# A change to a kernel

A Trainium2 kernel in raw Bass. Each change is traced through the code before it is run; then its result is given, and at the end why.

## The inputs

From the reference program:

~~~python
D_MODEL = 1024
BATCH = 1
SEQ = 512
DEPTH = 1
POOL_WIDTH = D_MODEL // 2
POOL_WINDOWS = (2, 4, 8, 16)
N_POOL_GROUPS = len(POOL_WINDOWS)
POOL_GROUP = POOL_WIDTH // N_POOL_GROUPS
HEAD_DIM = 64
N_HEADS = (D_MODEL // 2) // HEAD_DIM
N_KV = 2
HEADS_PER_KV = N_HEADS // N_KV
Q_WIDTH = N_HEADS * HEAD_DIM
KV_WIDTH = N_KV * HEAD_DIM
CMP_STRIDE = 16
CMP_BLOCK = 2 * CMP_STRIDE
CMP_HIDDEN = 4 * HEAD_DIM
SLC_BLOCK = 64
N_SELECT = 16
WINDOW = 512
Q_BLOCK = SLC_BLOCK
ALIBI_MAX = 8.0
MIX_SIZES = (POOL_WIDTH, Q_WIDTH, KV_WIDTH, KV_WIDTH, KV_WIDTH, KV_WIDTH, KV_WIDTH, KV_WIDTH, 3 * N_HEADS, 2 * D_MODEL)
MIX_IN = sum(MIX_SIZES)
V_SLOTS = (3, 5, 7)
D_FF = 2816
ALPHA = (2.0 * DEPTH) ** 0.25
BETA = (8.0 * DEPTH) ** -0.25
LN_EPS = 1e-5
NEG = -1e30
FORCE = 1e9
kernel_name = 'hybrid_pool_nsa_macaron_block'
~~~

The reference program's inputs, by name, type and shape:

~~~text
x: float32 [1, 512, 1024]
c: float32 [1, 1024]
ln_in_g: float32 [1024]
ln_in_b: float32 [1024]
w_ada: float32 [1, 1024, 9216]
b_ada: float32 [1, 9216]
ffn1_w_in: float32 [1, 1024, 5632]
ffn1_w_out: float32 [1, 2816, 1024]
ln1_g: float32 [1, 1024]
ln1_b: float32 [1, 1024]
w_mix_in: float32 [1, 1024, 3864]
pool_w: float32 [1, 4, 128, 128]
pool_scale: float32 [1, 512]
cmp_pos_k: float32 [1, 32, 64]
cmp_k_w1: float32 [1, 2048, 256]
cmp_k_w2: float32 [1, 256, 64]
cmp_pos_v: float32 [1, 32, 64]
cmp_v_w1: float32 [1, 2048, 256]
cmp_v_w2: float32 [1, 256, 64]
w_branch_a: float32 [1, 512, 1024]
w_branch_b: float32 [1, 512, 1024]
w_mix_out: float32 [1, 1024, 1024]
ln2_g: float32 [1, 1024]
ln2_b: float32 [1, 1024]
ffn2_w_in: float32 [1, 1024, 5632]
ffn2_w_out: float32 [1, 2816, 1024]
ln3_g: float32 [1, 1024]
ln3_b: float32 [1, 1024]
~~~

## The kernel

This version passes the check below. Parts that the changes do not touch are left out, as marked.

~~~python
import math
from contextlib import ExitStack
import numpy as np
import concourse.bass as bass
from concourse import mybir
F32 = mybir.dt.float32
F32R = mybir.dt.float32r
ALU = mybir.AluOpType
ACT = mybir.ActivationFunctionType
AX = mybir.AxisListType
P = 128
D = 1024
T = 512
KT = D // P
TT = T // P
F = 2816
FT = F // P
HEADS, HEAD = 8, 64
GROUPS = 2
HPG = HEADS // GROUPS
STRIDE = 16
N_CMP = T // STRIDE - 1
CROWS = 32 + N_CMP
CPAD = 32
HID_T = 2
PAIRS = 16
WINDOWS = (2, 4, 8, 16)
NEG = -1e30
EPS = 1e-5
ALPHA = 2.0 ** 0.25
GELU_A, GELU_B = math.sqrt(2.0 / math.pi), 0.044715
OUT_SPLIT = (8, 7, 7)
# ... lines 33 to 39 stand in the diff
B_BRANCH = B_MIX + len(MIX)
B_MIXOUT = B_BRANCH + 3 * KT
B_FFN2 = B_MIXOUT + KT
N_PANELS = B_FFN2 + IN_PANELS + OUT_PANELS
assert B_MIX % 4 == 0 and B_FFN2 % 4 == 0
C_BADA, C_LNG, C_LNB, C_PSCALE, C_C = 0, 72, 104, 136, 140
N_COLS = 148
# ... lines 47 to 61 stand in the diff
O_HLO = O_HHI + 4 * KT * T
O_RAW = O_HLO + 4 * KT * T
O_WHI = O_RAW + 2 * 4096
O_WLO = O_WHI + 4 * 4096
O_ADARAW = O_WLO + 4 * 4096
O_ACC = O_ADARAW + 3 * 2048
O_SCR = O_ACC + 3 * 4096
O_REGION = O_SCR + 4 * 2048
# ... lines 70 to 73 left out
def build(nc, xT, cols, ada_w, ada1, ffn_in, ffn_out, mix_w, pool_w, branch_w, mixout_w,
          w1, w2, pos, ident_in, dist_in, cbias_in, cmask_in, icnt_in, out):
    with ExitStack() as ctx:
        def at(name, shape, offset, dt=F32):
            return nc.alloc_sbuf_tensor_at(name, shape, dt, offset=offset)
        ctx.enter_context(nc.sbuf_tensor("whole", [P, 53200], F32))
# ... lines 80 to 85 left out
        ada_raw = at("ada_raw", [P, 3, 512], O_ADARAW)
# ... lines 87 to 89 left out
        act_hi = at("act_hi", [P, FT, T], O_REGION, F32R)
        act_lo = at("act_lo", [P, FT, T], O_REGION + FT * 2048, F32R)
        ada_first = [at(f"ada_first{k}", [P, KT, 2 * P], O_REGION + (8192 * k if k < 2 else 20480 + 8192 * k))
                     for k in range(KT)]
        R = O_REGION
        qT = at("qT", [P, 4, T], R)
        kT = at("kT", [P, 2, T], R + 8192)
        V = at("V", [P, 2, TT, P], R + 12288)
# ... lines 98 to 111 stand in the diff
        nmax = at("nmax", [P, 64], R + 56192)
        psumv = at("psumv", [P, 64], R + 56448)
        pscl = at("pscl", [P, 64], R + 56704)
        cst = at("cst", [P, 3, 32], R + 56960)
        pool_hi = at("pool_hi", [P, 4, T], R + 57344, F32R)
        pool_lo = at("pool_lo", [P, 4, T], R + 65536, F32R)
        o_hi = at("o_hi", [P, 4, T], R + 73728, F32R)
        o_lo = at("o_lo", [P, 4, T], R + 81920, F32R)
        w1k = at("w1k", [P, PAIRS, 256], R + 73728)
        mixed_hi = at("mixed_hi", [P, KT, T], R, F32R)
        mixed_lo = at("mixed_lo", [P, KT, T], R + 16384, F32R)
        tab = at("tab", [P, 2, 2, T], R + 32768)
        o = O_CONST
        ident = at("ident", [P, P], o)
        ones = at("ones", [P, P], o + 512)
        VC = at("VC", [P, P], o + 1024)
# ... lines 128 to 138 left out
        psum = ctx.enter_context(nc.psum_tensor("psum", [P, 8, T], F32))
        def bank(n, w=T):
            return psum[:, n, 0:w]
        def sem(name):
            return ctx.enter_context(nc.semaphore(name))
# ... lines 144 to 149 left out
        mixc_landed = sem("mixc_landed")
# ... lines 151 to 195 left out
        act_evac = sem("act_evac")
# ... lines 197 to 201 left out
        poolout_split = sem("poolout_split")
# ... lines 203 to 208 left out
        cmp_kv_taken = sem("cmp_kv_taken")
        gates_T = sem("gates_T")
        gates_taken = sem("gates_taken")
        cmp_scored = sem("cmp_scored")
        cmp_shifted = sem("cmp_shifted")
        cmp_exp = sem("cmp_exp")
        cmp_probs = sem("cmp_probs")
        cmp_PT = sem("cmp_PT")
        cmp_PT_taken = sem("cmp_PT_taken")
        v_turned = sem("v_turned")
        v_taken = sem("v_taken")
        bias_made = sem("bias_made")
# ... lines 221 to 226 stand in the diff
        turned_dve = sem("turned_dve")
        o_made = sem("o_made")
        o_hi_done = sem("o_hi_done")
        o_split = sem("o_split")
        br_tanh = sem("br_tanh")
        br_gated = sem("br_gated")
        br_mixed = sem("br_mixed")
        br_hi = sem("br_hi")
# ... lines 235 to 238 left out
        ADA_CHUNK = {1: 2, "mix": 5, 2: 8}
# ... lines 240 to 248 left out
        def _(sp):
            def panel(p, src, width=1024, slot=None):
                need(sp, split_done, p - 1)
                sp.dma_start(raw[:, slot, 0:width], src).then_inc(raw_landed[slot], 16)
            def ada_unit(phase, step, q):
                u = ADA_BASE[phase] + N_ADA[phase] * step + q
                need(sp, ada_used, u - (2 if N_ADA[phase] == 6 else 1))
                col = (ADA_CHUNK[phase] + q // 2) * 1024 + (q % 2) * 512
                sp.dma_start(ada_raw[:, q % 3, :], ada_w[step, :, col:col + 512]).then_inc(
                    ada_landed[q % 3], 16)
            def feed_forward(n):
# ... lines 260 to 278 left out
                with sp.Fori(0, 2) as it:
                    for m4 in range(4):
                        off = 0
# ... lines 282 to 287 left out
            for i in range(4):
                sp.dma_start(X[:, 2 * i:2 * i + 2, :], xT[:, 2 * i:2 * i + 2, :]).then_inc(
                    x_landed[i], 16)
            sp.dma_start(ada_first[0][:, :, :], ada1[0, :, :, :]).then_inc(ada0_landed[0], 16)
            for k in range(KT):
                for p in FIRST_LOADS[k]:
                    panel(p, ffn_in[0, p // 2, p % 2, :, :], slot=p % 2)
                if k:
                    sp.dma_start(ada_first[k][:, :, :], ada1[k, :, :, :]).then_inc(ada0_landed[k], 16)
            feed_forward(1)
            k8 = 0
            for i, name in enumerate(MIX):
                p = B_MIX + i
                if name == "poolw":
                    panel(p, pool_w[:, :], width=512, slot=p % 2)
                else:
                    panel(p, mix_w[k8, :, :], slot=p % 2)
                    k8 += 1
            def branch_panel(i):
                m, j = divmod(i, 3)
# ... lines 308 to 317 stand in the diff
                p = B_MIXOUT + m
                panel(p, mixout_w[m, :, :], slot=p % 2)
            feed_forward(2)
            for i, m in enumerate(LAST_ORDER):
                sp.wait_ge(x_scaled, 8 * 3 + i + 1)
                sp.dma_start(out[m, :, :], X[:, m, :]).then_inc(out_stored, 16)
            sp.wait_ge(out_stored, 16 * KT)
        @block.gpsimd
        def _(gp):
            gp.memset(ones[:, :], 1.0).then_inc(memset_done, 1)
            for m in range(1, KT):
                if m % 2 == 0 or m == 1:
                    gp.wait_ge(x_landed[m // 2], 16)
                need(gp, s_added, m - 1)
                a = X[:, 0, :] if m == 1 else scr[:, 0, :]
                gp.tensor_tensor(scr[:, 0, :], a, X[:, m, :], ALU.add).then_inc(s_added, 1)
            def split(p, slot):
                gp.wait_ge(split_hi, p + 1)
                gp.tensor_tensor(w_lo[:, slot, :], raw[:, slot % 2, :], w_hi[:, slot, :].bitcast(F32),
# ... lines 337 to 342 stand in the diff
                    for slot in range(4):
                        split(4 * it + slot, slot)
                for p in range(4 * tail, end):
# ... lines 346 to 354 stand in the diff
                        for p in FIRST_SPLITS[m]:
                            split(p, p % 4)
                    gp.wait_ge(h_hi_done, 8 * L + m + 1)
                    gp.tensor_tensor(h_lo[:, m, :], hbuf[:, m, :], h_hi[:, m, :].bitcast(F32),
                                     ALU.subtract).then_inc(h_split, 1)
            splits(start, N_PANELS)
            gp.wait_ge(z_done, 8 * 3)
            for m in range(POOL_NORM, KT):
                gp.wait_ge(rows_copied, 2 * 1 + 1)
                gp.tensor_tensor(X[:, m, :], X[:, m, :], scr[:, 2, :], ALU.mult).then_inc(pool_scaled, 1)
                gp.wait_ge(rows_copied, 2 * 1 + 2)
                gp.wait_ge(pool_scaled, m - POOL_NORM + 1)
                gp.tensor_tensor(X[:, m, :], X[:, m, :], scr[:, 3, :], ALU.subtract).then_inc(xhat_pool, 1)
        @block.tensor
        def _(pe):
            def product(o_, wslot, kk, xh, xl, first, last):
                ws = slice(kk * P, (kk + 1) * P)
# ... lines 372 to 397 left out
            def norm_stats(L):
# ... lines 399 to 404 left out
                for i in range(2):
                    pe.wait_ge(rows_made, 2 * L + i + 1)
                    pe.matmul(bank(6 + i), ones[:, :], scr[:, i, :], start=True, stop=True).then_inc(rows_ready, 1)
# ... lines 408 to 463 left out
            def k8_panel(name, h_wait=None):
                n = MIX8.index(name)
                b = n % 2
                if n in (2, 3):
                    pe.wait_ge(kv_blocks, 4 * (n - 1))
                if n > 3:
                    pe.wait_ge(act_evac, n - 3)
                p = pidx[name]
                panel_over_h(p, p % 4, b, h_wait)
# ... lines 473 to 475 left out
            pe.wait_ge(mixc_landed, 16 * 5)
# ... lines 477 to 496 left out
            for g in range(GROUPS):
                for kt in range(HID_T):
                    ins = pe.matmul(psum[0:31, 2, 64 + 64 * g:128 + 64 * g],
                                    hidden[:, 2 + kt, 32 * g:32 * g + N_CMP], w2s[:, 1, kt, :],
                                    start=(kt == 0), stop=(kt == 1))
            ins.then_inc(cmp_kv, 1)
            pe.wait_ge(act_evac, MIX8.index("gate") - 1)
            for t in range(TT):
                ins = pe.transpose(psum[:, 4, P * t:P * t + P], vT[:, 0, t * P:(t + 1) * P], ident[:, :])
            ins.then_inc(gates_T, 1)
            for name in ("q1", "q2", "q3"):
                k8_panel(name)
            pe.wait_ge(cmp_kv_taken, 2)
            pe.wait_ge(act_evac, MIX8.index("q3") - 1)
            for t in range(TT):
                for j in range(HPG):
                    col = ((t % 2) * HPG + j) * 2 * N_CMP
                    ins = pe.matmul(psum[:, 6 + t // 2, col:col + 2 * N_CMP], qT[:, j, t * P:(t + 1) * P],
                                    kcB[:, :], start=True, stop=True)
                if t % 2:
# ... lines 517 to 526 stand in the diff
                ins = product(bank(4 + g % 2), p % 4, g, pool_hi[:, g, :], pool_lo[:, g, :], True, True)
# ... lines 528 to 620 stand in the diff
            pe.wait_ge(br_mixed, KT - 1)
            pe.wait_ge(ada_used, ADA_BASE["mix"] + 8 * N_ADA["mix"])
            for m in range(KT):
                p = B_MIXOUT + m
                if m < 3:
                    turn_modulation(m, 2, 3 + m)
                if m >= 2:
                    pe.wait_ge(z_done, 8 + m - 1)
                pe.wait_ge(split_done, p + 1)
                for k in range(KT):
                    if m == 0:
                        pe.wait_ge(br_split, k + 1)
                    ins = product(bank(m % 2), p % 4, k, mixed_hi[:, k, :], mixed_lo[:, k, :],
# ... lines 634 to 639 left out
        def _(act):
            chain = [0]
            def link(ins):
                chain[0] += 1
                ins.then_inc(act_chain, 1)
                act.wait_ge(act_chain, chain[0])
            def split(p, slot, filled):
                act.wait_ge(raw_landed[slot % 2], 16 * filled)
                need(act, panels_used, p - 3)
                act.activation(w_hi[:, slot, :], raw[:, slot % 2, :], ACT.Copy).then_inc(split_hi, 1)
# ... lines 650 to 655 left out
            def wait_used(used):
                split_before(used)
                act.wait_ge(panels_used, used)
# ... lines 659 to 667 left out
            def norm(L):
                act.wait_ge(var_done, L + 1)
                act.activation(st[:, 4, :], st[:, 3, :], ACT.Sqrt).then_inc(std_done, 1)
                if L in (0, 3):
                    for i in range(2):
                        act.wait_ge(rows_ready, 2 * L + i + 1)
                        act.activation(scr[:, 2 + i, :], bank(6 + i), ACT.Copy).then_inc(rows_copied, 1)
                if L:
                    act.wait_ge(mod_ready, L + 1)
                if L < 3:
                    def make_h(m):
# ... lines 679 to 681 left out
                        act.activation(hbuf[:, m, :], X[:, m, :], ACT.Identity,
                                       bias=mod[:, 1, m:m + 1], scale=mod[:, 0, m:m + 1]).then_inc(h_made, 1)
                    if L:
                        make_h(0)
                    for m in range(KT):
# ... lines 687 to 694 left out
                        act.activation(h_hi[:, m, :], hbuf[:, m, :], ACT.Copy).then_inc(h_hi_done, 1)
# ... lines 696 to 699 left out
                for m in range(KT) if L < 3 else LAST_ORDER:
# ... lines 701 to 704 left out
                    act.activation(X[:, m, :], X[:, m, :], ACT.Identity,
                                   bias=mod[:, 3, m:m + 1], scale=mod[:, 2, m:m + 1]).then_inc(x_scaled, 1)
            def feed_forward(n):
                base, cb = in_base(n), chunk_base(n)
                def chunk(it, c2, b=None):
                    c = 2 * it + c2
                    if not (isinstance(c, int) and c == 0):
                        act.wait_ge(hidden_made, cb + c)
                        act.activation(act_hi[:, c - 1, :] if isinstance(c, int) else
                                       act_hi[:, bass.ds(c - 1, 1), :].rearrange("p o t -> p (o t)"),
                                       scr[:, 1 - c2, :], ACT.Copy).then_inc(act_hi_done, 1)
# ... lines 716 to 719 left out
                    act.activation(scr[:, c2, :], bank(2 * c2 if b is None else b), ACT.Tanh,
                                   scale=0.5).then_inc(tanh_done, 1)
# ... lines 722 to 739 left out
                act.activation(act_hi[:, FT - 1, :], scr[:, (FT - 1) % 2, :], ACT.Copy).then_inc(act_hi_done, 1)
            act.dma_start(colv[:, :], cols[:, :]).then_inc(cols_landed, 16)
            act.dma_start(ident[:, :], ident_in[:, :]).then_inc(const_landed, 16)
# ... lines 743 to 746 left out
            act.activation(cact[:, :], colv[:, C_C:C_C + 8], ACT.Tanh, scale=0.5).then_inc(c_tanh, 1)
# ... lines 748 to 757 left out
            act.wait_ge(panels_used, B_MIX)
            act.dma_start(w1k[:, :, :], w1[0, :, :, :]).then_inc(mixc_landed, 16)
            act.dma_start(w1v[:, :, :], w1[1, :, :, :]).then_inc(mixc_landed, 16)
            act.dma_start(cbias[:, :, :, :], cbias_in[:, :, :, :]).then_inc(mixc_landed, 16)
            act.dma_start(cmask[:, :, :], cmask_in[:, :, :]).then_inc(mixc_landed, 16)
            act.dma_start(dist[:, :], dist_in[:, :]).then_inc(mixc_landed, 16)
            norm(1)
            def taken(name):
                return B_MIX + MIX.index(name) + 1
            def k8_bank(name):
                return MIX8.index(name) % 2
            for g in range(4):
                wait_used(taken(f"u{g}"))
# ... lines 771 to 774 left out
                act.activation(pads[:, g % 2, 16:528], bank(k8_bank(f"u{g}")), ACT.Copy).then_inc(act_evac, 1)
                if g >= 1:
                    act.wait_ge(pool_delta, g + 1)
                    act.activation(pool_hi[:, g - 1, :], pads[:, 2 + (g - 1) % 2, 16:528],
                                   ACT.Copy).then_inc(pool_hi_done, 1)
            act.wait_ge(pool_delta, 5)
            act.activation(pool_hi[:, 3, :], pads[:, 3, 16:528], ACT.Copy).then_inc(pool_hi_done, 1)
            act.wait_ge(cmp_hidden, 1)
            hb = psum[0:CROWS, 2, :]
# ... lines 784 to 786 left out
            act.activation(sq, sq, ACT.Tanh, scale=GELU_A).then_inc(cmp_tanh, 1)
            wait_used(taken("gate"))
            act.activation(vT[:, 0, :], bank(k8_bank("gate")), ACT.Tanh, scale=0.5).then_inc(act_evac, 1)
            wait_used(taken("q0"))
            act.activation(qT[:, 0, :], bank(k8_bank("q0")), ACT.Copy, scale=HEAD ** -0.5).then_inc(act_evac, 1)
            for j in range(1, 4):
                wait_used(taken(f"q{j}"))
                act.activation(qT[:, j, :], bank(k8_bank(f"q{j}")), ACT.Copy, scale=HEAD ** -0.5).then_inc(act_evac, 1)
            act.wait_ge(cmp_shifted, 1)
            act.activation(Pc[:, :, :, 0:N_CMP], Pc[:, :, :, 0:N_CMP], ACT.Exp).then_inc(cmp_exp, 1)
# ... lines 797 to 837 stand in the diff
                    wait_used(B_BRANCH + 3 * m + q + 1)
# ... lines 839 to 844 stand in the diff
            for m in range(KT):
                split_before(B_MIXOUT + m + 1)
                square(2, m)
            norm(2)
            feed_forward(2)
            act.preload_act_table(ACT.Sqrt)
            for m in range(KT):
# ... lines 852 to 855 left out
        def _(dve):
            chain = [0]
            def link(ins):
                chain[0] += 1
                ins.then_inc(dve_chain, 1)
                dve.wait_ge(dve_chain, chain[0])
            def sums(L, m):
# ... lines 863 to 871 left out
                dve.tensor_tensor(scr[:, 0, :], a, X[:, m, :], ALU.add).then_inc(s_added, 1)
            def squares(L, m):
# ... lines 874 to 879 left out
                dve.tensor_tensor(scr[:, 1, :], a, scr[:, 2 + m % 2, :], ALU.add).then_inc(q_added, 1)
            def modulation(b, chunk):
# ... lines 882 to 885 left out
                dve.tensor_tensor(ada[:, 8 * chunk:8 * chunk + 8], colp[:, 0:8],
                                  colv[:, C_BADA + 8 * chunk:C_BADA + 8 * chunk + 8],
                                  ALU.add).then_inc(ada_taken, 1)
            def norm_columns(L):
                g = colv[:, C_LNG + 8 * L:C_LNG + 8 * L + 8]
                b = colv[:, C_LNB + 8 * L:C_LNB + 8 * L + 8]
                if L < 3:
# ... lines 893 to 899 left out
                    dve.tensor_tensor(mod[:, 1, :], mod[:, 1, :], sh, ALU.add).then_inc(mod_ready, 1)
# ... lines 901 to 903 left out
            def norm(L):
# ... lines 905 to 914 left out
                dve.tensor_scalar(st[:, 3, :], st[:, 3, :], 0.0, EPS, ALU.max, ALU.add).then_inc(var_done, 1)
# ... lines 916 to 929 left out
            def normalize_tile(L, m):
# ... lines 931 to 937 left out
                if m >= 1:
# ... lines 939 to 943 left out
                    dve.tensor_tensor(X[:, m - 1, :], X[:, m - 1, :], bank(7) if L in (1, 2) else scr[:, 3, :],
                                      ALU.subtract).then_inc(xhat_done, 1)
# ... lines 946 to 1042 left out
            def first_columns(k):
# ... lines 1044 to 1050 left out
                dve.scalar_tensor_tensor(mod[:, 1, k:k + 1], b0[:, k:k + 1], mod[:, 5, k:k + 1], ada[:, k:k + 1],
                                         ALU.mult, ALU.add).then_inc(first_mod, 1)
# ... lines 1053 to 1065 left out
            def taken(name):
                return B_MIX + MIX.index(name) + 1
# ... lines 1068 to 1072 left out
            for kv, name in enumerate(("kc", "vc")):
                dve.wait_ge(panels_used, taken(name))
                for half in range(2):
                    for r in range(2):
                        for g in range(GROUPS):
                            src = psum[64 * g:64 * g + 64, kv, r:T:2].rearrange("p (n i) -> p i n", i=8)
                            dst = blocks[64 * r:64 * r + 64, 2 * kv + half, :, 32 * g:32 * g + 32]
# ... lines 1080 to 1084 left out
            for g, w in enumerate(WINDOWS):
                dve.wait_ge(act_evac, g + 1)
# ... lines 1087 to 1098 left out
                head = cst[:, g % 2, 0:16]
# ... lines 1100 to 1102 left out
                dve.tensor_tensor(s[:, 16:32], head, u[:, 16:32], ALU.subtract).then_inc(pool_delta, 1)
                if g >= 1:
                    dve.wait_ge(pool_hi_done, g)
                    dve.tensor_tensor(pool_lo[:, g - 1, :], pads[:, 2 + (g - 1) % 2, 16:528],
                                      pool_hi[:, g - 1, :].bitcast(F32), ALU.subtract).then_inc(pool_split, 1)
            dve.wait_ge(pool_hi_done, 4)
            dve.tensor_tensor(pool_lo[:, 3, :], pads[:, 3, 16:528],
                              pool_hi[:, 3, :].bitcast(F32), ALU.subtract).then_inc(pool_split, 1)
# ... lines 1111 to 1117 left out
            dve.scalar_tensor_tensor(scr[0:CROWS, 0, :], sq, 1.0, hb, ALU.add, ALU.mult).then_inc(cmp_act, 1)
# ... lines 1119 to 1122 left out
            for g in range(GROUPS):
                rows = slice(64 * g, 64 * g + 64)
                ins = dve.tensor_scalar(kcB[rows, N_CMP * g:N_CMP * g + N_CMP], psum[rows, 2, 0:N_CMP], 0.5, None, ALU.mult)
            ins.then_inc(cmp_kv_taken, 1)
            for r in range(4):
                ins = dve.tensor_scalar(VC[32 * r:32 * r + 31, :], psum[0:31, 2, 64:192], 0.5, None, ALU.mult)
            ins.then_inc(cmp_kv_taken, 1)
            dve.wait_ge(gates_T, 1)
            gt = psum[:, 4, :].rearrange("p (t c) -> p t c", c=P)[:, :, 0:24]
            dve.tensor_scalar(G[:, :, :], gt, 0.5, 0.5, ALU.mult, ALU.add).then_inc(gates_taken, 1)
            Pv = Pc[:, :, :, 0:N_CMP]
            dve.wait_ge(mixc_landed, 16 * 5)
            for t in range(TT):
                dve.wait_ge(cmp_scored, t // 2 + 1)
                col = (t % 2) * HEADS * N_CMP
                src = psum[:, 6 + t // 2, col:col + HEADS * N_CMP].rearrange("p (j g n) -> p g j n", g=2, n=N_CMP)
# ... lines 1139 to 1141 left out
            link(dve.tensor_reduce(cst[:, 0, :], Pv, AX.X, ALU.max))
            def over_blocks(v, t):
                return v[:, 8 * t:8 * t + 8].rearrange("p (h o) -> p h o", o=1).broadcast_to([P, 8, N_CMP])
            for t in range(TT):
                ins = dve.tensor_tensor(Pc[:, t, :, 0:N_CMP], Pc[:, t, :, 0:N_CMP], over_blocks(cst[:, 0, :], t), ALU.subtract)
            ins.then_inc(cmp_shifted, 1)
            dve.wait_ge(cmp_exp, 1)
            link(dve.tensor_reduce(cst[:, 1, :], Pv, AX.X, ALU.add))
            link(dve.reciprocal(cst[:, 1, :], cst[:, 1, :]))
            dve.wait_ge(gates_taken, 1)
            link(dve.tensor_tensor(cst[:, 2, :].rearrange("p (t h) -> p t h", t=TT),
                                   cst[:, 1, :].rearrange("p (t h) -> p t h", t=TT), G[:, :, 0:24:3], ALU.mult))
            for t in range(TT):
                ins = dve.tensor_tensor(Pc[:, t, :, 0:N_CMP], Pc[:, t, :, 0:N_CMP], over_blocks(cst[:, 2, :], t), ALU.mult)
            link(ins)
            for t in range(TT):
# ... lines 1158 to 1222 stand in the diff
                                  ALU.subtract).then_inc(br_split, 1)
            for m in range(KT):
                b = 4 * (m % 2)
                for q in range(6):
                    ada_unit("mix", m, q)
                dve.wait_ge(panels_used, B_BRANCH + 3 * m + 3)
                for q in range(2):
                    dve.wait_ge(br_tanh, 2 * m + q + 1)
                    dve.scalar_tensor_tensor(tab[:, m % 2, q, :], tab[:, m % 2, q, :], 1.0, bank(b + 2 + q),
                                             ALU.add, ALU.mult).then_inc(br_gated, 1)
                dve.wait_ge(br_gated, 2 * m + 2)
                dve.tensor_tensor(tab[:, m % 2, 0, :], tab[:, m % 2, 0, :], tab[:, m % 2, 1, :],
                                  ALU.add).then_inc(br_mixed, 1)
# ... lines 1236 to 1247 left out
def _constants():
    p = np.arange(P)[:, None]
    rel = np.arange(T)[None, :] - (T - P)
    dist = np.where(rel > p, -1e34, -(p - rel)).astype(np.float32)
    t = np.arange(T)
    end = np.arange(N_CMP) * STRIDE + 2 * STRIDE - 1
# ... lines 1254 to 1266 left out
    at = {f"u{g}": np.arange(P) + P * g for g in range(4)}
# ... lines 1268 to 1270 left out
        at[n] = np.arange(P) + kv0 + P * i
# ... lines 1272 to 1276 left out
def kernel(**inputs):
# ... lines 1278 to 1300 left out
    heads = np.concatenate([np.concatenate([np.arange(64) + 64 * j, np.arange(64) + 64 * (4 + j)]) for j in range(4)])
# ... lines 1302 to 1310 left out
    ins = {}
    for name in arrays:
        arrays[name] = np.ascontiguousarray(arrays[name])
        ins[name] = nc.dram_tensor(f"in_{name}", arrays[name].shape, F32, kind="ExternalInput").ap()
# ... lines 1315 to 1320 left out
~~~

## The check

Each version is built for the chip and then run in the instruction-level simulator with its race detector on. The run must end, and the outputs must be finite and agree with the reference within bounds. A version can fail by a data race, a semaphore race, a deadlock, NaN or inf, wrong values, a read of memory that it has not written, or a refusal by the build. The simulator fills memory that was never written with NaN and refuses most reads of bytes that still belong to an earlier tile.

## Change 1, to the kernel above

~~~diff
--- before.py
+++ after.py
@@ -33,7 +33,7 @@
 IN_PANELS = 2 * FT
 OUT_PANELS = 3 * KT
 MIX = ["kc", "vc", "u0", "u1", "u2", "u3", "gate", "q0", "q1", "q2", "q3", "kslc", "kwin",
-       "poolw", "vslc", "vwin"]
+       "vslc", "vwin", "poolw"]
 MIX8 = [n for n in MIX if n != "poolw"]
 B_FFN1 = 0
 B_MIX = B_FFN1 + IN_PANELS + OUT_PANELS
@@ -47,15 +47,18 @@
 LNS = 4
 P_OFF = [0, 128, 384, 768]
 P_LEN = 1280
-PT_OFF = [0, 512, 896, 1152]
-PT_GROUPS = [[0], [1], [2, 3]]
-PT_BANK = [4, 5, 0]
+PAIR_UNITS = [(j, br) for j in range(HPG) for br in range(2)]
+NPU = len(PAIR_UNITS)
+TURNS = [(0, (0, 1)), (1, (0, 1)), (2, (0,)), (2, (1,)), (3, (0,)), (3, (1,))]
+TURN_BANK = [4, 5, 7]
+PT_T = 3 * P
+PT_LEN = 13 * P
+O_BANK = 6
 FIRST = 6
 FIRST_LOADS = [[0, 1], [], [2], [3], [], [4], [5], [6]]
 FIRST_SPLITS = [[2], [3], [], [4], [5], [], [6], []]
 POOL_NORM = 5
 LAST_ORDER = [0, 1, 5, 2, 3, 6, 4, 7]
-UNITS = [(h, br) for h in range(HEADS) for br in range(2)]
 SBUF_BASE = 16512
 O_X = SBUF_BASE
 O_HHI = O_X + 4 * KT * T
@@ -98,14 +101,14 @@
         vT = at("vT", [P, 2, T], R + 16384)
         w1v = at("w1v", [P, PAIRS, 256], R)
         blocks = at("blocks", [P, 4, PAIRS // 2, 64], R + 20480)
-        PT = at("PT", [P, 2, P_LEN], R + 20480)
-        Pr = at("Pr", [P, 2, P_LEN], R + 30720)
+        PT = at("PT", [P, 2, 2, PT_LEN], O_ADARAW)
+        Pr = at("Pr", [P, 2, 2, P_LEN], R + 20480)
         pads = at("pads", [P, 4, 528], R + 30720)
         hidden = at("hidden", [P, 4, 64], R + 39168)
         cbias = at("cbias", [P, TT, HEADS, N_CMP], R + 40960)
         PcT = at("PcT", [P, GROUPS, T], R + 40960)
         dist = at("dist", [P, T], R + 45056)
-        abias = at("abias", [P, 2, T], R + 47104)
+        abias = [at("abias0", [P, 2, T], R + 47104), at("abias1", [P, 2, T], R + 16384)]
         Pc = at("Pc", [P, TT, HEADS, CPAD], R + 51200)
         cmask = at("cmask", [P, TT, CPAD], R + 55296)
         G = at("G", [P, TT, 24], R + 55808)
@@ -221,6 +224,7 @@
         scored = sem("scored")
         shifted = sem("shifted")
         exp_done = sem("exp_done")
+        scales_made = sem("scales_made")
         probs_ready = sem("probs_ready")
         turned = sem("turned")
         turned_act = sem("turned_act")
@@ -308,10 +312,12 @@
                 if m < KT:
                     src = branch_w[m, :, :] if j == 2 else mix_w[k8 + 2 * m + j, :, :]
                     panel(B_BRANCH + i, src, slot=(B_BRANCH + i) % 2)
-            branch_panel(0)
-            branch_panel(1)
+            for i in range(5):
+                branch_panel(i)
+            sp.wait_ge(o_made, NPU - 1)
             for i in range(3 * KT):
-                branch_panel(i + 2)
+                if i >= 3:
+                    branch_panel(i + 2)
                 for q in range(2 * (i % 3), 2 * (i % 3) + 2):
                     ada_unit("mix", i // 3, q)
             for m in range(KT):
@@ -337,6 +343,10 @@
                                  ALU.subtract).then_inc(split_done, 1)
             def splits(start, end):
                 head, tail = -(-start // 4), end // 4
+                if head >= tail:
+                    for p in range(start, end):
+                        split(p, p % 4)
+                    return
                 for p in range(start, 4 * head):
                     split(p, p % 4)
                 with gp.Fori(head, tail) as it:
@@ -346,9 +356,38 @@
                     split(p, p % 4)
             split(0, 0)
             split(1, 1)
+            def alibi(j):
+                if j >= 2:
+                    gp.wait_ge(shifted, 16 * (j - 1))
+                if j == 1:
+                    gp.wait_ge(v_turned, 2)
+                for hd in range(2):
+                    gp.tensor_scalar(abias[j % 2][:, hd, :], dist[:, :], 2.0 ** -(HPG * hd + j + 1), None,
+                                     ALU.mult).then_inc(bias_made, 1)
+            def normalize(u):
+                for t in range(TT):
+                    if t in (0, 3):
+                        gp.wait_ge(scales_made, 2 * u + (1 if t == 0 else 2))
+                    for hd in range(2):
+                        n = 8 * u + 2 * t + hd
+                        pr = Pr[:, u % 2, hd, P_OFF[t]:P_OFF[t] + P * (t + 1)]
+                        gp.tensor_scalar(pr, pr, pscl[:, n:n + 1], None, ALU.mult).then_inc(probs_ready, 1)
             for L, end in enumerate((B_FFN1, B_MIX, B_FFN2)):
-                if L:
+                if L == 1:
                     splits(start, end + 3)
+                if L == 2:
+                    splits(start, B_MIX + MIX.index("kwin") + 1)
+                    gp.wait_ge(mixc_landed, 16 * 5)
+                    alibi(0)
+                    splits(B_MIX + MIX.index("kwin") + 1, B_BRANCH)
+                    normalize(0)
+                    alibi(1)
+                    splits(B_BRANCH, B_BRANCH + 4)
+                    for u in range(1, NPU):
+                        normalize(u)
+                        if u % 2 and u // 2 + 2 < HPG:
+                            alibi(u // 2 + 2)
+                    splits(B_BRANCH + 4, end + 3)
                 start = end + 3 if L else 7
                 for m in range(KT):
                     if L == 0:
@@ -517,10 +556,44 @@
                     ins.then_inc(cmp_scored, 1)
             k8_panel("kslc")
             k8_panel("kwin")
+            def score(u, t):
+                j, br = PAIR_UNITS[u]
+                w = P * (t + 1)
+                if u:
+                    b = 2 * (t % 2)
+                    pe.wait_ge(shifted, 2 * (4 * u + t - 1))
+                    if u == 1 and t == 0:
+                        pe.wait_ge(act_evac, MIX8.index("vwin") - 1)
+                    if u == 1 and t == 1:
+                        pe.wait_ge(v_taken, 2)
+                else:
+                    b = (2, 4, 6, 2)[t]
+                    if t == 0:
+                        pe.wait_ge(act_evac, MIX8.index("kwin") - 1)
+                        pe.wait_ge(gates_taken, 1)
+                        pe.wait_ge(cmp_kv_taken, 2)
+                    if t == 2:
+                        pe.wait_ge(cmp_shifted, 1)
+                    if t == 3:
+                        pe.wait_ge(shifted, 2)
+                for hd in range(2):
+                    rows = slice(64 * hd, 64 * hd + 64)
+                    ins = pe.matmul(bank(b + hd, w), qT[rows, j, t * P:(t + 1) * P], kT[rows, br, 0:w],
+                                    start=True, stop=True)
+                ins.then_inc(scored, 1)
+            for t in range(TT):
+                score(0, t)
+            k8_panel("vslc")
+            k8_panel("vwin")
+            pe.wait_ge(shifted, 8)
+            for v in range(2):
+                pe.wait_ge(act_evac, MIX8.index("vslc") - 1 + v)
+                for t in range(TT):
+                    ins = pe.transpose(psum[:, 2 + v, P * t:P * t + P], vT[:, v, t * P:(t + 1) * P], ident[:, :])
+                ins.then_inc(v_turned, 1)
             p = pidx["poolw"]
             pe.wait_ge(split_done, p + 1)
             pe.wait_ge(pool_split, 4)
-            pe.wait_ge(gates_taken, 1)
             for g in range(4):
                 if g >= 2:
                     pe.wait_ge(poolout_split, g - 1)
@@ -528,93 +601,90 @@
                 if g < 3:
                     ins.then_inc(pool_mixed, 1)
             ins.then_inc(panels_used, 1)
-            k8_panel("vslc")
-            k8_panel("vwin")
-            for v in range(2):
-                pe.wait_ge(act_evac, MIX8.index("vslc") - 1 + v)
-                for t in range(TT):
-                    ins = pe.transpose(psum[:, 2 + v, P * t:P * t + P], vT[:, v, t * P:(t + 1) * P], ident[:, :])
-                ins.then_inc(v_turned, 1)
             pe.wait_ge(cmp_probs, 1)
-            pe.wait_ge(poolout_split, 4)
             for g in range(GROUPS):
+                pe.wait_ge(poolout_split, 3 + g)
                 for t in range(TT):
                     ins = pe.transpose(psum[:, 4 + g, P * t:P * t + P],
                                        Pc[:, t, HPG * g:HPG * g + HPG, :].rearrange("p h n -> p (h n)"),
                                        ident[:, :])
                 ins.then_inc(cmp_PT, 1)
-            def scores(u):
-                h, br = UNITS[u]
-                j, g = h % HPG, h // HPG
-                for t in range(TT):
-                    n = 4 * u + t
-                    if n >= 3:
-                        pe.wait_ge(shifted, n - 2)
-                    elif n:
-                        pe.wait_ge(v_taken, n)
-                    w = P * (t + 1)
-                    pe.matmul(bank(1 + n % 3, w), qT[64 * g:64 * g + 64, j, t * P:(t + 1) * P],
-                              kT[64 * g:64 * g + 64, br, 0:w], start=True, stop=True).then_inc(scored, 1)
-            def turn(u):
-                pe.wait_ge(probs_ready, u + 1)
-                for gi, kts in enumerate(PT_GROUPS):
-                    if u == 0:
-                        if gi < 2:
-                            pe.wait_ge(cmp_PT_taken, gi + 1)
-                    elif gi == 1:
-                        pe.wait_ge(turned_dve, u)
-                    else:
-                        pe.wait_ge(turned_act, 2 * u - 1 + gi // 2)
-                    col = 0
-                    for kt in kts:
-                        for t in range(kt, TT):
-                            src = Pr[:, u % 2, P_OFF[t] + kt * P:P_OFF[t] + (kt + 1) * P]
-                            ins = pe.transpose(psum[:, PT_BANK[gi], col:col + P], src, ident[:, :])
-                            col += P
-                    ins.then_inc(turned, 1)
+            def turn(u, i):
+                t, heads = TURNS[i]
+                pe.wait_ge(probs_ready, 8 * u + 2 * t + heads[-1] + 1)
+                if u == 0 and i < 2:
+                    pe.wait_ge(cmp_PT_taken, i + 1)
+                elif i % 2 == 0 and i + 6 * u >= 3:
+                    pe.wait_ge(turned_act, 3 * u + i // 2 - 1)
+                elif i + 6 * u >= 3:
+                    pe.wait_ge(turned_dve, 3 * u + (i - 1) // 2)
+                col = 0
+                for hd in heads:
+                    for kt in range(t + 1):
+                        ins = pe.transpose(psum[:, TURN_BANK[i % 3], col:col + P],
+                                           Pr[:, u % 2, hd, P_OFF[t] + kt * P:P_OFF[t] + (kt + 1) * P], ident[:, :])
+                        col += P
+                ins.then_inc(turned, 1)
             def weigh(u):
-                h, br = UNITS[u]
-                g = h // HPG
-                b = 6 + h % 2
+                j, br = PAIR_UNITS[u]
+                r = 32 * j
+                halves = (slice(0, 64), slice(64, 128))
                 if br == 0:
-                    if h >= 2:
-                        pe.wait_ge(o_split, h - 1)
-                    r = 32 * (h % HPG)
-                    pe.matmul(bank(b), VC[r:r + N_CMP, :], PcT[r:r + N_CMP, g, :],
-                              start=True, stop=False)
-                pe.wait_ge(turned_act, 2 * u + 2)
-                pe.wait_ge(turned_dve, u + 1)
+                    if j:
+                        pe.wait_ge(o_split, j)
+                    for hd in range(2):
+                        pe.matmul(psum[halves[hd], O_BANK, :], VC[r:r + N_CMP, halves[hd]],
+                                  PcT[r:r + N_CMP, hd, :], start=True, stop=False)
+                pe.wait_ge(turned_act, 3 * u + 3)
+                pe.wait_ge(turned_dve, 3 * u + 3)
                 for kt in range(TT):
-                    w = T - kt * P
-                    ins = pe.matmul(psum[:, b, kt * P:T], V[:, br, kt, :],
-                                    PT[:, u % 2, PT_OFF[kt]:PT_OFF[kt] + w],
-                                    start=False, stop=(br == 1 and kt == TT - 1))
+                    for hd in range(2):
+                        if kt == 2:
+                            pt = PT[:, u % 2, hd, 2 * PT_T:4 * PT_T].rearrange("p (t c) -> p t c", c=PT_T)[:, :, 2 * P:]
+                        elif kt == 3:
+                            pt = PT[:, u % 2, hd, 12 * P:].rearrange("p (t c) -> p t c", c=P)
+                        else:
+                            pt = PT[:, u % 2, hd, 4 * P * kt:4 * P * kt + PT_T * (TT - kt)]\
+                                .rearrange("p (t c) -> p t c", c=PT_T)[:, :, 0:P]
+                        ins = pe.matmul(psum[halves[hd], O_BANK, kt * P:T].rearrange("p (t c) -> p t c", c=P),
+                                        V[:, br, kt, halves[hd]], pt,
+                                        start=False, stop=(br == 1 and kt == TT - 1))
                 ins.then_inc(o_made, 1)
-            for s in range(len(UNITS) + 2):
-                if s < len(UNITS):
-                    scores(s)
-                if 1 <= s <= len(UNITS):
-                    turn(s - 1)
+            for s in range(1, NPU + 1):
+                if s < NPU:
+                    score(s, 0)
+                    score(s, 1)
                 if s >= 2:
                     weigh(s - 2)
+                turn(s - 1, 0)
+                turn(s - 1, 1)
+                if s < NPU:
+                    score(s, 2)
+                turn(s - 1, 2)
+                turn(s - 1, 3)
+                if s < NPU:
+                    score(s, 3)
+                turn(s - 1, 4)
+                turn(s - 1, 5)
             for m in range(KT):
                 p = B_BRANCH + 3 * m
                 b = 4 * (m % 2)
                 if m >= 2:
                     pe.wait_ge(br_mixed, m - 1)
                 if m == 0:
-                    pe.wait_ge(turned_act, 2 * len(UNITS))
-                    pe.wait_ge(shifted, 4 * len(UNITS))
+                    pe.wait_ge(shifted, 8 * NPU)
                 if m == 1:
-                    pe.wait_ge(o_split, HEADS)
+                    pe.wait_ge(o_split, HPG)
                 panel_over_h(p, p % 4, b)
                 panel_over_h(p + 1, (p + 1) % 4, b + 1)
                 p += 2
+                if m == 0:
+                    weigh(NPU - 1)
                 pe.wait_ge(split_done, p + 1)
-                if m == 0:
-                    pe.wait_ge(o_split, HEADS)
                 for k in range(4):
                     product(bank(b + 2), p % 4, k, pool_hi[:, k, :], pool_lo[:, k, :], k == 0, k == 3)
+                if m == 0:
+                    pe.wait_ge(o_split, HPG)
                 for k in range(4):
                     ins = product(bank(b + 3), p % 4, 4 + k, o_hi[:, k, :], o_lo[:, k, :], k == 0, k == 3)
                 ins.then_inc(panels_used, 1)
@@ -797,41 +867,50 @@
             for br, name in enumerate(("kslc", "kwin")):
                 wait_used(taken(name))
                 act.activation(kT[:, br, :], bank(k8_bank(name)), ACT.Copy).then_inc(act_evac, 1)
+            def exps(u, t):
+                for hd in range(2):
+                    n = 8 * u + 2 * t + hd
+                    act.wait_ge(shifted, n + 1)
+                    pr = Pr[:, u % 2, hd, P_OFF[t]:P_OFF[t] + P * (t + 1)]
+                    act.activation(pr, pr, ACT.Exp, bias=nmax[:, n:n + 1], scale=-1.0,
+                                   accum_out=psumv[:, n:n + 1]).then_inc(exp_done, 1)
+            def take_turned(u, i):
+                if u >= 2:
+                    act.wait_ge(o_made, u - 1)
+                act.wait_ge(turned, 6 * u + i + 1)
+                t, heads = TURNS[i]
+                w = P * (t + 1)
+                dst = PT[:, u % 2, heads[0]:heads[-1] + 1, PT_T * t:PT_T * t + w]
+                src = bank(TURN_BANK[i % 3], w * len(heads)).rearrange("p (h c) -> p h c", c=w)
+                act.activation(dst, src, ACT.Copy).then_inc(turned_act, 1)
+            def take_heads(j):
+                act.wait_ge(o_made, 2 * j + 2)
+                act.activation(o_hi[:, j, :], bank(O_BANK), ACT.Copy).then_inc(o_hi_done, 1)
+            for t in range(TT):
+                exps(0, t)
+            for v, name in enumerate(("vslc", "vwin")):
+                wait_used(taken(name))
+                act.activation(vT[:, v, :], bank(k8_bank(name)), ACT.Copy).then_inc(act_evac, 1)
             for g in range(4):
                 act.wait_ge(pool_mixed, g + 1) if g < 3 else wait_used(taken("poolw"))
                 act.activation(pool_hi[:, g, :], bank(4 + g % 2), ACT.Copy,
                                scale=colv[:, C_PSCALE + g:C_PSCALE + g + 1]).then_inc(poolout_hi, 1)
-            for v, name in enumerate(("vslc", "vwin")):
-                wait_used(taken(name))
-                act.activation(vT[:, v, :], bank(k8_bank(name)), ACT.Copy).then_inc(act_evac, 1)
-            def exps(u):
-                for t in range(TT):
-                    n = 4 * u + t
-                    act.wait_ge(shifted, n + 1)
-                    pr = Pr[:, u % 2, P_OFF[t]:P_OFF[t] + P * (t + 1)]
-                    act.activation(pr, pr, ACT.Exp, bias=nmax[:, n:n + 1], scale=-1.0,
-                                   accum_out=psumv[:, n:n + 1]).then_inc(exp_done, 1)
-            def take_turned(u):
-                if u >= 2:
-                    act.wait_ge(o_made, u - 1)
-                for gi in (0, 2):
-                    act.wait_ge(turned, 3 * u + gi + 1)
-                    w = 512 if gi == 0 else 384
-                    off = PT_OFF[PT_GROUPS[gi][0]]
-                    act.activation(PT[:, u % 2, off:off + w], bank(PT_BANK[gi], w), ACT.Copy).then_inc(turned_act, 1)
-            def take_head(h):
-                j, g = h % HPG, h // HPG
-                act.wait_ge(o_made, 2 * h + 2)
-                act.activation(o_hi[64 * g:64 * g + 64, j, :], psum[64 * g:64 * g + 64, 6 + h % 2, :],
-                               ACT.Copy).then_inc(o_hi_done, 1)
             split_before(B_BRANCH + 1)
-            for s in range(len(UNITS) + 2):
-                if s < len(UNITS):
-                    exps(s)
-                if 1 <= s <= len(UNITS):
-                    take_turned(s - 1)
-                if s >= 2 and UNITS[s - 2][1] == 1:
-                    take_head(UNITS[s - 2][0])
+            for s in range(1, NPU + 2):
+                if s >= 2:
+                    take_turned(s - 2, 5)
+                if s < NPU:
+                    exps(s, 0)
+                    exps(s, 1)
+                if s <= NPU:
+                    take_turned(s - 1, 1)
+                    take_turned(s - 1, 3)
+                if s < NPU:
+                    exps(s, 2)
+                if s >= 3 and s % 2 and s <= NPU:
+                    take_heads((s - 3) // 2)
+                if s < NPU:
+                    exps(s, 3)
             for m in range(KT):
                 b = 4 * (m % 2)
                 for q in range(2):
@@ -839,6 +918,8 @@
                     if m >= 2 and q == 0:
                         act.wait_ge(br_split, m - 1)
                     act.activation(tab[:, m % 2, q, :], bank(b + q), ACT.Tanh, scale=0.5).then_inc(br_tanh, 1)
+                if m == 0:
+                    take_heads(HPG - 1)
                 act.wait_ge(br_mixed, m + 1)
                 act.activation(mixed_hi[:, m, :], tab[:, m % 2, 0, :], ACT.Copy).then_inc(br_hi, 1)
             act.preload_act_table(ACT.Sqrt)
@@ -1158,65 +1239,74 @@
                 ins = dve.tensor_tensor(Pc[:, t, :, 0:N_CMP], Pc[:, t, :, 0:N_CMP],
                                         cmask[:, t:t + 1, 0:N_CMP].broadcast_to([P, 8, N_CMP]), ALU.mult)
             ins.then_inc(cmp_probs, 1)
+            def shift(u, t):
+                j, br = PAIR_UNITS[u]
+                w = P * (t + 1)
+                dve.wait_ge(bias_made, 2 * j + 2)
+                if u >= 2:
+                    dve.wait_ge(turned, 6 * (u - 1))
+                dve.wait_ge(scored, 4 * u + t + 1)
+                b = 2 * (t % 2) if u else (2, 4, 6, 2)[t]
+                for hd in range(2):
+                    n = 8 * u + 2 * t + hd
+                    dve.tensor_tensor_reduce(Pr[:, u % 2, hd, P_OFF[t]:P_OFF[t] + w], bank(b + hd, w),
+                                             abias[j % 2][:, hd, T - w:T], -1.0, 1e30, ALU.add, ALU.min,
+                                             nmax[:, n:n + 1]).then_inc(shifted, 1)
+            def scales(u, part):
+                j, br = PAIR_UNITS[u]
+                ts = slice(0, 3) if part == 0 else slice(3, 4)
+                cs = slice(8 * u + 2 * ts.start, 8 * u + 2 * ts.stop)
+                dve.wait_ge(exp_done, cs.stop)
+                link(dve.reciprocal(pscl[:, cs], psumv[:, cs]))
+                c = 3 * j + 1 + br
+                dve.tensor_tensor(pscl[:, cs].rearrange("p (t h) -> p t h", h=2),
+                                  pscl[:, cs].rearrange("p (t h) -> p t h", h=2),
+                                  G[:, ts, c:c + 3 * HPG + 1:3 * HPG], ALU.mult).then_inc(scales_made, 1)
+            def take_turned(u, i):
+                if u >= 2:
+                    dve.wait_ge(o_made, u - 1)
+                dve.wait_ge(turned, 6 * u + i + 1)
+                t, heads = TURNS[i]
+                w = P * (t + 1)
+                dst = PT[:, u % 2, heads[0]:heads[-1] + 1, PT_T * t:PT_T * t + w]
+                src = bank(TURN_BANK[i % 3], w * len(heads)).rearrange("p (h c) -> p h c", c=w)
+                dve.tensor_copy(dst, src).then_inc(turned_dve, 1)
+            def take_heads(j):
+                dve.wait_ge(o_hi_done, j + 1)
+                dve.tensor_tensor(o_lo[:, j, :], bank(O_BANK), o_hi[:, j, :].bitcast(F32),
+                                  ALU.subtract).then_inc(o_split, 1)
+            for t in range(TT):
+                shift(0, t)
+            scales(0, 0)
+            scales(0, 1)
+            for v in range(2):
+                dve.wait_ge(v_turned, v + 1)
+                dve.tensor_copy(V[:, v, :, :].rearrange("p t c -> p (t c)"), bank(2 + v)).then_inc(v_taken, 1)
             for g in range(4):
                 dve.wait_ge(poolout_hi, g + 1)
                 dve.scalar_tensor_tensor(pool_lo[:, g, :], bank(4 + g % 2), colv[:, C_PSCALE + g:C_PSCALE + g + 1],
                                          pool_hi[:, g, :].bitcast(F32), ALU.mult, ALU.subtract).then_inc(poolout_split, 1)
-            for v in range(2):
-                dve.wait_ge(v_turned, v + 1)
-                dve.tensor_copy(V[:, v, :, :].rearrange("p t c -> p (t c)"), bank(2 + v)).then_inc(v_taken, 1)
             for g in range(GROUPS):
                 dve.wait_ge(cmp_PT, g + 1)
                 dve.tensor_copy(PcT[:, g, :], bank(4 + g)).then_inc(cmp_PT_taken, 1)
-            def alibi(h):
-                dve.tensor_scalar(abias[:, h % 2, :], dist[:, :], 2.0 ** -(h + 1), None, ALU.mult).then_inc(bias_made, 1)
-            def shift(u):
-                h, br = UNITS[u]
-                dve.wait_ge(bias_made, h + 1)
-                if u >= 2:
-                    dve.wait_ge(turned, 3 * (u - 1))
-                for t in range(TT):
-                    n = 4 * u + t
-                    w = P * (t + 1)
-                    dve.wait_ge(scored, n + 1)
-                    dve.tensor_tensor_reduce(Pr[:, u % 2, P_OFF[t]:P_OFF[t] + w], bank(1 + n % 3, w),
-                                             abias[:, h % 2, T - w:T], -1.0, 1e30, ALU.add, ALU.min,
-                                             nmax[:, n:n + 1]).then_inc(shifted, 1)
-            def normalize(u):
-                h, br = UNITS[u]
-                dve.wait_ge(exp_done, 4 * u + 4)
-                s4 = slice(4 * u, 4 * u + 4)
-                link(dve.reciprocal(pscl[:, s4], psumv[:, s4]))
-                link(dve.tensor_tensor(pscl[:, s4], pscl[:, s4], G[:, :, 3 * h + 1 + br], ALU.mult))
-                for t in range(TT):
-                    n = 4 * u + t
-                    pr = Pr[:, u % 2, P_OFF[t]:P_OFF[t] + P * (t + 1)]
-                    ins = dve.tensor_scalar(pr, pr, pscl[:, n:n + 1], None, ALU.mult)
-                ins.then_inc(probs_ready, 1)
-                if br == 0 and h + 1 < HEADS:
-                    alibi(h + 1)
-            def take_turned(u):
-                if u >= 2:
-                    dve.wait_ge(o_made, u - 1)
-                dve.wait_ge(turned, 3 * u + 2)
-                off = PT_OFF[1]
-                dve.tensor_copy(PT[:, u % 2, off:off + 384], bank(PT_BANK[1], 384)).then_inc(turned_dve, 1)
-            def take_head(h):
-                j, g = h % HPG, h // HPG
-                dve.wait_ge(o_hi_done, h + 1)
-                rows = slice(64 * g, 64 * g + 64)
-                dve.tensor_tensor(o_lo[rows, j, :], psum[rows, 6 + h % 2, :], o_hi[rows, j, :].bitcast(F32),
-                                  ALU.subtract).then_inc(o_split, 1)
-            alibi(0)
-            for s in range(len(UNITS) + 2):
-                if s < len(UNITS):
-                    shift(s)
-                if 1 <= s <= len(UNITS):
-                    take_turned(s - 1)
-                if s < len(UNITS):
-                    normalize(s)
-                if s >= 2 and UNITS[s - 2][1] == 1:
-                    take_head(UNITS[s - 2][0])
+            for s in range(1, NPU + 2):
+                if s >= 2:
+                    take_turned(s - 2, 4)
+                if s < NPU:
+                    shift(s, 0)
+                    shift(s, 1)
+                if 2 <= s <= NPU:
+                    scales(s - 1, 1)
+                if s <= NPU:
+                    take_turned(s - 1, 0)
+                    take_turned(s - 1, 2)
+                if s < NPU:
+                    shift(s, 2)
+                if s >= 3 and s % 2:
+                    take_heads((s - 3) // 2)
+                if s < NPU:
+                    shift(s, 3)
+                    scales(s, 0)
             def mixed_lo_part(m):
                 dve.wait_ge(br_hi, m + 1)
                 dve.tensor_tensor(mixed_lo[:, m, :], tab[:, m % 2, 0, :], mixed_hi[:, m, :].bitcast(F32),
~~~

### Trace

1. The hunks, in order.
- `MIX`: `poolw` moves to index 15, vslc to 13 and vwin to 14.
- Constants: eight units `(j, br)`, six turns each, banks 4, 5, 7, and `O_BANK` 6.
- Memory: `PT` moves to `O_ADARAW`, `Pr` to R+20480 with two heads, and `abias[1]` to R+16384.
- New semaphore `scales_made`.
- sync: five branch panels are loaded early, then `o_made`.
- gpsimd: `alibi`, `normalize`, and `splits` cut into pieces.
- PE: `score`, `turn`, `weigh` reordered. ACT and DVE: matching loops, with `take_turned` divided by parity.

2. Panel order. `B_MIX` = 44+24 = 68, `B_BRANCH` = 84, `B_FFN2` = 116. `mix_w` advances `k8` only for names other than `poolw`, and `MIX8` is unchanged, so the weights still match. The preload covers branch panels 0 to 4. Trips i=0,1,2 skip the load and i=3 loads 5, so none is lost or doubled.

3. gpsimd splits. L=1 gives 7..71. L=2 gives 71..81, 81..84, 84..88, 88..119. For 81..84 head = tail = 21, so the fallback runs; for 84..88 the loop is `Fori(21, 22)`. The pieces are contiguous. Does 84..88 get its `split_hi`? The body of ACT's `split_before` is left out. `need(act, panels_used, p - 3)` permits panel 87 once panel 83 is used, and the old handover at `end + 3` beside `act.wait_ge(panels_used, B_MIX)` fits a reach of used+2. `split_before(B_BRANCH + 1)` then reaches 87, before ACT's unit loop. Panel 88 needs `split_done` 87 for its load, which is met.

4. Bytes of `PT`: 2·2·1664·4 = 26624. ada_raw 6144 + acc 12288 + scr 8192 = 26624, ending exactly at `O_REGION`. Slot 0 is bytes 0..13312, slot 1 is 13312..26624. Can the mix-phase DMA into ada_raw (0..6144) hit live data? It touches slot 0 only, whose last reader is `weigh(6)`; `sp.wait_ge(o_made, NPU - 1)` waits for 7, its completion. Can DVE's acc work hit slot 1 before `weigh(7)`? At s=9 DVE runs `take_heads(3)`, waiting `o_hi_done` 4, which ACT raises after `o_made` 8. The overlap is ordered.

5. `Pr` is 20480 bytes, R+20480..40960, over blocks, pads and hidden. DVE's `shift(0, 0)` follows its own pads work, `pool_hi_done` 4 and the compressed results that consumed blocks and hidden. ACT's `tab` write at R+32768 comes after panel 84 is used, and PE issued that panel behind every turn. `abias[1]` covers vT (R+16384..20480); `alibi(1)` waits `v_turned` 2, raised once both transposes have read vT. `mixed_lo` covers the same bytes after all shifts.

6. `alibi` reuse: j=2 waits `shifted` 16 (units 0, 1), j=3 waits 32 (units 2, 3 included). DVE waits `bias_made` 2j+2. The slope 2^-(4hd+j+1) equals the old 2^-(h+1) with h=4hd+j. dist is covered by `mixc_landed` 80 before `alibi(0)`.

7. Score banks. Unit 0 uses 2/3, 4/5, 6/7, 2/3. `score(0,0)` waits for kwin's evacuation (`act_evac` 11), gates taken and kv taken; t=2 waits `cmp_shifted`, which clears 6/7; t=3 waits `shifted` 2. Later units use 0/1 and 2/3. (1,0) waits `act_evac` 13 and (1,1) waits `v_taken` 2. In general `shifted` 2(4u+t-1) covers the tile two back: (2,0) waits 14, tile 6, which is (1,2). The two heads use different row tiles but different banks, so the row-tile collision that the Trainium skill's PSUM page warns of is avoided. V transposes and `poolw` follow `shifted` 8, and cmp transposes wait `poolout_split` 3 and 4 for banks 4 and 5.

8. Turn banks. Index k=6u+i uses bank k%3 of the three, so k-3 must have been taken, and it has the other parity. Even i: ACT's count through k-3 is 3u+i/2-1, as written. Odd i: DVE's is 3u+(i-1)/2, as written. First trips: (0,0) and (0,1) wait `cmp_PT_taken`; (0,2) on bank 7 has no wait in `turn`. Is bank 7 free? Its last reader was `shift(0,2)`, and PE already waited `shifted` 8. Every `probs_ready` value matches normalize's n order.

9. `PT` layout puts block (t, kt) at 384t+128kt. kt=0 reads 0, 384, 768, 1152. kt=1 starts at 512: 512, 896, 1280. kt=2 takes columns 256 on of 768..1536: 1024, 1408. kt=3 reads 1536..1664. All match and end at 1664. Output views are [64, 4-kt, 128], equal to the moving shape.

10. Accumulation in bank 6. Two `start=True` matmuls open groups in partitions 0..63 and 64..127. By the Trainium skill's PSUM page the bits are cleared per bank and written quadrant, so the second does not spoil the first. Rows 32j of `PcT[:, hd]` are head 4hd+j, and `VC` columns 64hd are its group. The K=31 to K=128 change existed before; whether the builder objects to a 31-row, 64-column tile cannot be read here, though both start at allowed partitions.

11. `scales`: G columns c and c+12, slice end at most 24, shapes (3,2) and (1,2). The reciprocal is linked before its reader. Increments run (0,0),(0,1),(1,0),(1,1)..., matching 2u+1 and 2u+2. pscl, nmax and psumv have 64 columns for 64 uses. The gpsimd operands are all in SBUF.

12. Deadlock, s=1: shift(1,0), (1,1) free score(1,2), (1,3); take (0,0), (0,2) by DVE and (0,1), (0,3) by ACT free turns 3, 4, 5. `scales(1,0)` needs `exp_done` 14, after ACT's `exps(1,2)`. s=2: DVE's `take(0,4)` and ACT's `take(0,5)` come first, so `weigh(0)` gets 3 and 3. shift(2,0) needs `turned` 6 and `bias_made` 4, both reachable. s=3: `weigh(1)` gives `o_made` 2, ACT takes heads 0, DVE splits them, and `weigh(2)` at s=4 finds `o_split` 1. s=8: `weigh(6)` finds `o_split` 3 and releases sync. Tail: ACT's two tanh need panels 84 and 85, which PE issues before `weigh(7)`; `wait_used(86)` may split 88, preloaded. `weigh(7)` needs 24 and 24, supplied at s=9. ACT then reaches `o_made` 8, and PE's m=0 finishes on `o_split` 4. No cycle appears.

13. Branch m=1 writes banks 4..7. Waits 24/24 cover 4, 5, 7 and `o_split` 4 covers 6. m=0 writes 0..3 after `shifted` 64. PT overwrites wait `o_made` u-1, unit u-2's weigh.

14. No fault was found. The riskiest new access is `PT` over ada_raw, acc and scr, closed for DMA by `sp.wait_ge(o_made, NPU - 1)` and for DVE by `dve.wait_ge(o_hi_done, j + 1)`. What remains is the hidden split helper and the builder's view of the new tiles. The forecast is a pass.

Verdict before the run: it passes the check (chance of passing: 88 in 100).

### Result

The version passed the check. It also gave the right result on a Trainium2 chip.

## Why change 1 passed

A near version deadlocked:

~~~text
DeadlockException: Deadlock detected!
simulate(): machine quiescent with 17 timeline(s) still parked — deadlock:
  Core 0: SP waits for PE, PE waits for ACT, ACT waits for SP.
  The program has branches, so an instruction said to be still to come may never run.
  Core 0: SP is stuck at I-446 (EventSemaphore, just before kernel.py:261): o_made (Sem198) is 0 and must be >= 7. PE I-2792 (Matmult, kernel.py:649) would add 1, but comes 23 instructions after I-2765, where PE is stuck; 7 more instructions would add to it.
  Core 0: PE is stuck at I-2765 (Matmult, kernel.py:624): turn
~~~

From that version to this one:

~~~diff
--- before.py
+++ after.py
@@ -313,10 +313,10 @@
                     src = branch_w[m, :, :] if j == 2 else mix_w[k8 + 2 * m + j, :, :]
                     panel(B_BRANCH + i, src, slot=(B_BRANCH + i) % 2)
-            branch_panel(0)
-            branch_panel(1)
+            for i in range(5):
+                branch_panel(i)
+            sp.wait_ge(o_made, NPU - 1)
             for i in range(3 * KT):
-                branch_panel(i + 2)
-                if i == 0:
-                    sp.wait_ge(o_made, NPU - 1)
+                if i >= 3:
+                    branch_panel(i + 2)
                 for q in range(2 * (i % 3), 2 * (i % 3) + 2):
                     ada_unit("mix", i // 3, q)
~~~

The easiest place to break is the order between sync's `sp.wait_ge(o_made, NPU - 1)` and the branch panel loads. The wait keeps the mix-phase `ada_raw` DMA off `PT`, but it needs seven `weigh` calls first. Before its unit loop ACT runs `split_before(B_BRANCH + 1)`. gpsimd's `splits(B_BRANCH, B_BRANCH + 4)` stands before `normalize(1)` and needs `split_hi` through panel 87.

The near version loaded panels 84, 85 and, in trip 0, 86; then sync waited. Panel 87 had not been requested. Its message fits: SP waits for `o_made` 7 with the value 0, PE is stuck in `turn`, and ACT waits for SP. The message does not name ACT's wait; likely it is `raw_landed` for panel 87. PE's wait is likely `turned_act` 1 in `turn(0, 4)`, since `turn(0, 3)` takes its bank from DVE and `turn(0, 2)` has no bank wait.

Here `for i in range(5): branch_panel(i)` requests 84 to 88 before the wait. Each load waits only for earlier splits, so 87 lands and the cycle is gone. The rule comes from the code and the message: sync issues in order, so a load behind a wait cannot feed the work that meets it. A version that preloads only through 87 was not run.

The trace in hindsight. The forecast was right. Steps 3 and 12 decided it: step 3 inferred that `split_before(B_BRANCH + 1)` reaches panel 87, and step 12 found no cycle. Neither asked whether sync requests 87 before its `o_made` wait, though step 2 lists panels 0 to 4 as preloaded; step 14 put the main risk in the `PT` overlay instead. The reach of used+2 in step 3 rested on a left-out helper; the near version's deadlock supports it. The pass settles step 10's doubt about the builder accepting the 31-row, 64-column tile, and the reported chip result was right too.

To carry over. When a wait is put in front of loads on an in-order queue to protect reused memory, list which of those loads the engines that must meet the wait consume first, prefetch reach included, and check that each is issued before it.
